# A change to a kernel

A Trainium2 kernel in raw Bass. Each change is traced through the code before it is run; then its result is given, and at the end why.

## The inputs

From the reference program:

~~~python
D_MODEL = 2048
BATCH = 1
SEQ = 512
DEPTH = 1
DEC_BATCH = 8
DEC_SEQ = 1
PAST_LEN = 4096
PAGE_SIZE = 128
D_HG = D_MODEL // 2
D_NSA = D_MODEL - D_HG
HG_DK = 128
HG_DV = 128
HG_HEADS = D_HG // HG_DK
HG_CHUNK = 32
NSA_DH = 64
NSA_HEADS = D_NSA // NSA_DH
NSA_KV_HEADS = 4
NSA_GROUP = NSA_HEADS // NSA_KV_HEADS
KV_DIM = NSA_KV_HEADS * NSA_DH
CMP_L = 32
CMP_D = 16
CMP_R = CMP_L // CMP_D
CMP_HID = 2 * NSA_DH
SLC_L = 64
N_SEL = 16
WINDOW = 512
SLC_QBLK = 16
WIN_QBLK = 128
D_IN = 4 * D_HG + 2 * D_NSA + 6 * KV_DIM + 3 * NSA_HEADS
ALPHA = (2.0 * DEPTH) ** 0.25
BETA = (8.0 * DEPTH) ** -0.25
LN_EPS = 1e-5
RMS_EPS = 1e-6
FORCED_SCORE = 1e4
kernel_name = 'hymba_hgrn2_nsa_decode_step'
_drawn_inputs = setup_inputs
def setup_inputs(seed: int = 0) -> dict:
    key = jax.random.key(seed)
    ks = jax.random.split(key, 16)
    nrm = jax.random.normal
    f32 = jnp.float32
    n_pages = PAST_LEN // PAGE_SIZE
    n_pool = (DEC_BATCH * n_pages * 5) // 4
    win_buf = min(WINDOW, PAST_LEN)
    x_prompt = nrm(ks[0], (BATCH, SEQ, D_MODEL), f32)
    x_sample = nrm(ks[1], (DEC_BATCH, DEC_SEQ, D_MODEL), f32)
    cache_kv = nrm(ks[2], (DEPTH, n_pool, PAGE_SIZE, 4, NSA_KV_HEADS, NSA_DH), f32)
    cache_win = nrm(ks[3], (DEPTH, DEC_BATCH, win_buf, 2, NSA_KV_HEADS, NSA_DH), f32)
    state_hgrn = 0.5 * nrm(ks[4], (DEPTH, DEC_BATCH, HG_HEADS, HG_DK, HG_DV), f32)
    page_table = jax.random.permutation(ks[5], n_pool)[:DEC_BATCH * n_pages].reshape(DEC_BATCH, n_pages).astype(jnp.int32)
    w_in = nrm(ks[6], (DEPTH, D_MODEL, D_IN), f32) * D_MODEL ** -0.5
    hg_lb = nrm(ks[7], (DEPTH + 1, D_HG), f32)
    hg_norm_g = 1.0 + 0.02 * nrm(ks[8], (DEPTH, D_HG), f32)
    cmp_w1 = nrm(ks[9], (DEPTH, 2, CMP_L, NSA_DH, CMP_HID), f32) * (CMP_L * NSA_DH) ** -0.5
    cmp_w2 = nrm(ks[10], (DEPTH, 2, CMP_HID, NSA_DH), f32) * CMP_HID ** -0.5
    cmp_pe = 0.5 * nrm(ks[11], (DEPTH, 2, CMP_L, NSA_DH), f32)
    w_out = nrm(ks[12], (DEPTH, D_MODEL, D_MODEL), f32) * (BETA * D_MODEL ** -0.5)
    ln_g = 1.0 + 0.02 * nrm(ks[13], (DEPTH, D_MODEL), f32)
    ln_b = 0.02 * nrm(ks[14], (DEPTH, D_MODEL), f32)
    return {'x_prompt': x_prompt, 'x_sample': x_sample, 'cache_kv': cache_kv, 'cache_win': cache_win,
            'state_hgrn': state_hgrn, 'page_table': page_table, 'w_in': w_in, 'hg_lb': hg_lb,
            'hg_norm_g': hg_norm_g, 'cmp_w1': cmp_w1, 'cmp_w2': cmp_w2, 'cmp_pe': cmp_pe,
            'w_out': w_out, 'ln_g': ln_g, 'ln_b': ln_b}
def setup_inputs(seed=0):
    import zlib
    import numpy as np
    out = dict(_drawn_inputs(seed))
    spreads = {}
    factors = {'cache_kv': 7.487, 'hg_norm_g': 8.0, 'ln_g': 2.755, 'ln_b': 2.788}
    for name, (base, spread) in spreads.items():
        noise = np.random.default_rng([zlib.crc32(name.encode()), seed]).standard_normal(out[name].shape)
        drawn = base * np.exp(spread * noise) if base else spread * noise
        out[name] = jnp.asarray(drawn.astype(out[name].dtype))
    for name, factor in factors.items():
        out[name] = (out[name] * factor).astype(out[name].dtype)
    return out
~~~

## The kernel

This version passes the check below. Parts that the changes do not touch are left out, as marked.

~~~python
from contextlib import ExitStack
import numpy as np
import concourse.bass as bass
from concourse import mybir
F32 = mybir.dt.float32
I32 = mybir.dt.int32
U32 = mybir.dt.uint32
ALU = mybir.AluOpType
ACT = mybir.ActivationFunctionType
AX_X = mybir.AxisListType.X
P = 128
D = 2048
KT = D // P
SEQ = 512
NB = 8
# ... lines 16 to 18 left out
HG = 8
KVH, G, DH = 4, 4, 64
CL, CD = 32, 16
SL = 64
NSEL = 16
PAST, PAGE, NPAGE = 4096, 128, 32
NSUB = PAST // CD
NCMP = NSUB - 1
PSUB = SEQ // CD
PCMP = PSUB - 1
NBLK = PAST // SL
WIN = 512
LEVELS = (64, 32, 16, 8, 4, 2, 1)
NLEV = len(LEVELS) + 1
SCALE = DH ** -0.5
# ... lines 34 to 41 left out
C_ID, C_ONE, C_CAUS = 0, 128, 256
C_SLOT = 384
C_EXP = C_SLOT + NBLK
C_HALF = C_EXP + 32
# ... lines 46 to 53 stand in the diff
L_CM = L_RST + SEQ
L_N = L_CM + NQT * 32
def _constants():
    c = np.zeros((P, C_N), np.float32)
    r = np.arange(P)
    c[:, C_ID:C_ID + P] = np.eye(P)
    c[:, C_ONE:C_ONE + P] = 1.0
    c[:, C_CAUS:C_CAUS + P] = np.where(r[None, :] <= r[:, None], 0.0, NEG)
# ... lines 62 to 75 stand in the diff
    return c
def _prompt_constants():
    c = np.zeros((P, L_N), np.float32)
    r = np.arange(P)
# ... lines 80 to 89 left out
def _semaphores(nc, ctx, prefix=""):
# ... lines 91 to 94 left out
    def sem(name):
        made.append(nc.alloc_semaphore(prefix + name))
        return made[-1]
# ... lines 98 to 107 left out
def hgrn_phase(nc, io, keep):
    const, masks, oT = keep["const"], keep["masks"], keep["oT"]
    cst = lambda a, n: const[:, a:a + n]
    ident, ones = cst(C_ID, P), cst(C_ONE, P)
    with ExitStack() as ctx:
        sb = lambda name, shape, dt=F32: ctx.enter_context(nc.sbuf_tensor(name, shape, dt))
        ps = lambda name, shape: ctx.enter_context(nc.psum_tensor(name, shape, F32))
        sem = _semaphores(nc, ctx)
# ... lines 116 to 121 left out
        hp = sb("hp", [P, 4])
        en, ep = sb("en", [P, T]), sb("ep", [P, T])
        fT, kT = sb("fT", [P, T]), sb("kT", [P, T])
        logf, A = sb("logf", [P, SEQ]), sb("A", [P, SEQ])
        EA, kd = sb("EA", [P, SEQ]), sb("kd", [P, SEQ])
        qA = sb("qA", [P, SEQ])
        X = [sb(f"X{L}", [P, SEQ]) for L in LEVELS]
# ... lines 129 to 137 left out
        pO = ps("pO", [P, 512])
        pM = ps("pM", [P, NQT, P])
        x_in, par_in, pgp_in = [sem(f"x_in{a}") for a in range(4)], sem("par_in"), sem("pgp_in")
# ... lines 141 to 156 left out
        after = leads.after
# ... lines 158 to 327 left out
        def _(act):
# ... lines 329 to 360 left out
            def norm(h):
                after(act, ms, h + 1)
                nc.scalar.activation(rs[:, 0:SEQ].rearrange("p (a b) -> p a b", a=4), lev[:, 0:4, :], ACT.Ln,
                                     scale=1.0 / P, bias=const[:, C_EPS:C_EPS + 1]).then_inc(lnm, 1)
                nc.scalar.activation(rs[:, SEQ:T], lev[:, 4, 0:NB], ACT.Ln,
                                     scale=1.0 / P, bias=const[:, C_EPS:C_EPS + 1]).then_inc(lnm, 1)
# ... lines 367 to 391 left out
        def _(v):
# ... lines 393 to 409 left out
            def gates(h):
                nc.vector.tensor_copy(hp[:, 0:2].unsqueeze(2), lbx[:, 3:5, bass.ds(h, 1)])
                nc.vector.tensor_copy(hp[:, 2:3], normg[:, bass.ds(h, 1)]).then_inc(hp_ready, 1)
                after(v, exps, h + 1)
                after(v, hp_ready, h + 1)
                nc.vector.tensor_scalar(fT[:], en[:], hp[:, 1:2], hp[:, 0:1], ALU.mult, ALU.add).then_inc(fk1, 1)
                nc.vector.tensor_scalar(kT[:], ep[:], hp[:, 1:2], None, ALU.mult).then_inc(fk, 1)
                after(v, lf, h + 1)
                nc.vector.tensor_tensor_scan(A[:], masks[:, L_RST:L_RST + SEQ], logf[:], 0.0,
                                             ALU.mult, ALU.add).then_inc(scan, 1)
                after(v, scan, h + 1)
                A4, kd4 = (t[:].rearrange("p (c t) -> p c t", c=NQT) for t in (A, kd))
                nc.vector.tensor_tensor(kd4, A4[:, :, P - 1:P].to_broadcast([P, NQT, P]), A4,
                                        ALU.subtract).then_inc(dlast, 1)
                for n, L in enumerate(LEVELS):
                    a, x = halves(A[:], L), halves(X[n][:], L)
                    mid = a[:, :, 0, L - 1:L].to_broadcast([P, SEQ // (2 * L), L])
                    nc.vector.tensor_tensor(x[:, :, 0, :], mid, a[:, :, 0, :], ALU.subtract)
                    nc.vector.tensor_tensor(x[:, :, 1, :], a[:, :, 1, :], mid, ALU.subtract).then_inc(dlev, 1)
# ... lines 429 to 493 left out
class Chain:
    def __init__(self, eng, sem, i, n, plain=None):
        self.eng, self.sem, self.start, self.n, self.k, self.plain = eng, sem, i * n, n, 0, plain
    def __call__(self, instruction, before_plain=False):
        instruction.then_inc(self.sem, 1)
        self.k += 1
        self.eng.wait_ge(self.sem, self.start + self.k)
        if before_plain:
            self.plain(self.eng)
    def end(self):
        assert self.k == self.n, self.k
def need(eng, sem, n):
    if n > 0:
        eng.wait_ge(sem, n)
# ... lines 508 to 514 stand in the diff
    HEAD = NKV + 2
    order = [4 * HG + KV0 + s for s in range(NKV)] + [4 * HG + BG0, 4 * HG]
# ... lines 517 to 523 left out
    for i in range(STEPS):
# ... lines 525 to 528 left out
        done = {}
# ... lines 530 to 533 left out
    with ExitStack() as ctx:
        sb = lambda name, shape, dt=F32: ctx.enter_context(nc.sbuf_tensor(name, shape, dt))
        ps = lambda name, shape: ctx.enter_context(nc.psum_tensor(name, shape, F32))
        sem = _semaphores(nc, ctx, "m_")
# ... lines 538 to 554 left out
        PTc = flat[0:32, 3072:4096].rearrange("p (a n) -> p a n", a=2)
        flat = PT[:].rearrange("p b a n -> p (b a n)")
        sg, hs = (flat[:, a:a + 8 * PCMP].rearrange("p (a h n) -> p a h n", a=2, h=KVH) for a in (2048, 2304))
# ... lines 558 to 560 left out
        pS = [ps(f"mpS{n}", [P, 2, 512]) for n in range(2)]
        pT, pO = ps("mpT", [P, 512]), ps("mpO", [P, 512])
# ... lines 563 to 569 stand in the diff
        pe_a, pe_v, pv, th_r, ng_r, fin = sem("pe_a"), sem("pe_v"), sem("pv"), sem("th_r"), sem("ng_r"), sem("fin")
# ... lines 571 to 623 left out
        def _(pe):
# ... lines 625 to 636 left out
            def page_rows():
                pe.wait_ge(pag_w, 1)
                nc.tensor.transpose(pS[1][:, 1, 400:400 + 2 * NB], pagw.rearrange("p g s -> p (g s)"),
                                    ident[0:2 * NB, 0:2 * NB]).then_inc(pag_t, 1)
# ... lines 641 to 650 left out
            def biases():
                pe.wait_ge(par_in, 48)
# ... lines 653 to 657 left out
                mm.then_inc(bias, 1)
            def hidden(kind):
                if kind == 0:
                    pe.wait_ge(xc, 4 * KVH)
                    pe.wait_ge(bias_r, 1)
                out = pS[1][:, 1, 0:256].rearrange("p (a h n) -> p a h n", a=2, h=KVH)
                for n in range(CL // 2):
                    r, jp = divmod(n, CD // 2)
                    mm = nc.tensor.matmul(out[:, kind, :, 0:PCMP], w1[:, kind, n, :], XT[:, kind, :, jp, r:r + PCMP],
                                          start=(n == 0), stop=(n == CL // 2 - 1))
# ... lines 668 to 679 stand in the diff
                mm.then_inc(kct, 1)
            def scores(U):
# ... lines 682 to 689 left out
                for qr in range(NQT) if br is None else (qt,):
                    for par in range(2):
                        rows = slice(par * DH, (par + 1) * DH)
                        if br is None:
                            out, keys = pS[U % 2][:, par, 32 * qr:32 * qr + PCMP], kcT[rows, hp, :]
                        else:
                            n = (qt + 1) * P
                            out, keys = pS[U % 2][:, par, 0:n], Kr[rows, 2 * br + hp, 0:n]
# ... lines 698 to 749 left out
            for t in range(SLOTS):
# ... lines 751 to 762 left out
                U = t - LAG_V
# ... lines 764 to 766 left out
        def _(act):
# ... lines 768 to 776 left out
            def gates():
                act.wait_ge(turned, NKV + 1)
                nc.scalar.activation(gN[:].rearrange("p c n -> p (c n)"), pT[:], ACT.Sigmoid).then_inc(bg_s, 1)
                act.wait_ge(evac, NKV + 1)
                for n in range(3):
                    nc.scalar.activation(gS[0:16, n, :], bgT[32 * n:32 * n + 16, SEQ:T], ACT.Sigmoid)
            def hidden():
                act.wait_ge(hid, 2)
                out = pS[1][:, 1, 0:256].rearrange("p (a h n) -> p a h n", a=2, h=KVH)
                for kind in range(2):
                    nc.scalar.activation(sg[:, kind], out[:, kind, :, 0:PCMP], ACT.Sigmoid,
                                         bias=hb[:, kind:kind + 1]).then_inc(hsig, 1)
            def exps(U):
# ... lines 790 to 796 left out
                for par in range(2):
                    ins = nc.scalar.activation(Pb[U % 3][:, par, 0:n], pS[U % 2][:, par, 0:n], ACT.Exp,
                                               bias=nm[U % 2][:, par:par + 1], scale=SCALE,
# ... lines 800 to 810 left out
            def bend(i):
                act.wait_ge(evac, ng_strip(i) + 1)
                need(act, ng_r, i)
                nc.scalar.activation(th[:], ng[i % 2][:], ACT.Tanh, scale=0.5).then_inc(th_r, 1)
            act.sem_inc(evac, 4)
            for s in range(4, HEAD):
                if s == 10:
                    act.wait_ge(bias_r, 1)
# ... lines 819 to 833 left out
        def _(pool):
            for n in range(2 * KVH):
                par = n % 2
                pool.wait_ge(evac, n // 2 + 1)
                rows = (home(n // 2)[par * DH:(par + 1) * DH, 0:SEQ].rearrange("p (n j a) -> p a j n", j=CD // 2, a=2))
# ... lines 839 to 849 stand in the diff
                for par in range(2):
                    if br is None:
                        nc.gpsimd.tensor_tensor(cs[:, par], cs[:, par],
                                                crd[:, par, :].unsqueeze(2).to_broadcast([P, NQT, 32]),
# ... lines 854 to 858 left out
            def page(r):
# ... lines 860 to 863 left out
                pool.indirect_dma_start(
                    out=X1[:, r, :], out_offset=None, in_=pairs,
                    in_offset=bass.IndirectOffsetOnAxis(ap=row[:, 1, r:r + 1], axis=0)).then_inc(keep["x_in1"][r // 8], 16)
# ... lines 867 to 874 left out
        def _(v):
            V = nc.vector
            cm = keep["masks"][:, L_CM:L_CM + NQT * 32].rearrange("p (q n) -> p q n", q=NQT)
            V.tensor_scalar(cneg[:], cm, -NEG, NEG, ALU.mult, ALU.add).then_inc(cn, 1)
# ... lines 879 to 968 left out
            for s in range(NKV):
                copy_rows(s)
                if s == 2:
                    v.wait_ge(pag_t, 1)
                    V.tensor_scalar(pagf, pS[1][:, 1, 400:400 + 2 * NB], 2.0 * PAGE, const[:, C_SUB:C_SUB + 1],
                                    ALU.mult, ALU.add).then_inc(pag_f, 1)
                    v.wait_ge(pag_f, 1)
                    V.scalar_tensor_tensor(row[:], const[:, C_SLOT:C_SLOT + CD].unsqueeze(1).to_broadcast(
                        [P, 2 * NB, CD]), 2.0, pagf.unsqueeze(2).to_broadcast([P, 2 * NB, CD]), ALU.mult,
                        ALU.add).then_inc(row_r, 1)
                if s == 5:
                    V.tensor_copy(keep["ksS"][:], Kr[:, 0:2, SEQ:T])
                if s == 4:
                    v.wait_ge(bias, 1)
                    V.tensor_copy(hb[:], pS[1][:, 1, 0:2]).then_inc(bias_r, 1)
# ... lines 984 to 989 left out
            for t in range(SLOTS):
# ... lines 991 to 1001 left out
                if u == 2 and i:
# ... lines 1003 to 1010 stand in the diff
    RUN = (KVH + 1) * DH
# ... lines 1012 to 1014 left out
    ident = const[:, C_ID:C_ID + P]
    cache = io["cache"]
    with ExitStack() as ctx:
        sb = lambda name, shape, dt=F32: ctx.enter_context(nc.sbuf_tensor(name, shape, dt))
        ps = lambda name, shape: ctx.enter_context(nc.psum_tensor(name, shape, F32))
        sem = _semaphores(nc, ctx, "d_")
        X = [sb("Xr0", [P, CD, 2 * KVH * DH]), keep["X1"]]
        XT = [sb(f"XT{n}", [P, CD // 2, KVH, HSUB + 1]) for n in range(2)]
        hs2 = sb("hs2", [P, 2, KVH, HSUB])
        hs = [hs2[:, n] for n in range(2)]
        kcT, vc = sb("kcT", [P, 2, NSUB]), sb("vc", [P, 2, KVH * DH])
        KV, Vg = sb("KV", [P, 2, KVH, RUN]), sb("Vg", [P, NT, KVH, DH])
# ... lines 1027 to 1041 stand in the diff
        rb = sb("rb", [KVH, NB, NBLK])
        rhs = sb("rhs", [KVH, 2, KVH, NT])
        gi = [sb(f"gi{n}", [P, KVH * NT], I32) for n in range(2)]
        row = keep["row"]
        pages = pg[0:KVH, 0:NB * NPAGE].bitcast(I32)
        tb = [ps(f"dtb{n}", [P, 512]) for n in range(2)]
        pH = [ps(f"dpH{n}", [P, 512]) for n in range(2)]
        pK, pO = ps("dpK", [P, 512]), ps("dpO", [P, 512])
        pS = ps("dpS", [P, 1024])
# ... lines 1051 to 1055 left out
        yq = Vg[0:NB].rearrange("p t h d -> p (t h d)").rearrange("p (q n) -> p q n", q=NQ4)
        ys = KgT[0:NB, 0, 0:512]
        flat = hs2[:].rearrange("p a h n -> p (a h n)")
# ... lines 1059 to 1064 stand in the diff
        g_in, v_r, kn_r = sem("g_in"), sem("v_r"), sem("kn_r")
        tr, ev = [sem("tr0"), sem("tr1")], [sem("ev0"), sem("ev1")]
        hid, sgm, hs_r = ([sem(f"{n}{b}") for b in range(2)] for n in ("hid", "sgm", "hs"))
        k2, k2_e = sem("k2"), sem("k2_e")
        init, bchain, cchain = (sem(n) for n in ("init", "bchain", "cchain"))
        q_r, cs, nm_c, e_c, pn_r, ptc_e, pv_c, acc_r = (
            sem(n) for n in ("q_r", "cs", "nm_c", "e_c", "pn_r", "ptc_e", "pv_c", "acc_r"))
        imp_r, imp, sc_r, rhs_r, ix, gi_r = (sem(n) for n in ("imp_r", "imp", "sc_r", "rhs_r", "ix", "gi_r"))
        ss, nm_s, e_s, sw, nm_w, e_w = (sem(n) for n in ("ss", "nm_s", "e_s", "sw", "nm_w", "e_w"))
        pts_e, ptw_e, pv_s, pv_w, om_r, c_done = (sem(n) for n in ("pts_e", "ptw_e", "pv_s", "pv_w", "om_r", "c_done"))
        wo_in = [sem("wo_in0"), sem("wo_in1")]
        z_in, gb_in, y_out = sem("z_in"), sem("gb_in"), sem("y_out")
        mm_r, yp_r, yq_r, ys_r, add_r, adds_r = (sem(n) for n in ("mm", "yp", "yq", "ys", "add", "adds"))
        st_r, mv_r, ln_r, rs_r, cg_r, z_r = (sem(n) for n in ("st", "mv", "lnv", "rs", "cg", "z"))
        block = ctx.enter_context(nc.Block())
        PIECES = {
            (0, 3): "second", (1, 3): "second", (2, 3): "second", (3, 3): "second",
            (0, 1): "queries", (0, 5): "scores", (0, 8): "weights", (0, 10): "turned", (0, 11): "sums",
# ... lines 1083 to 1091 stand in the diff
            if name == "second":
# ... lines 1093 to 1226 left out
        def _(pe):
# ... lines 1228 to 1242 left out
            def product(p, g, n):
                if p >= NB:
# ... lines 1245 to 1250 stand in the diff
                    if g >= 2:
# ... lines 1252 to 1280 left out
            def second(which):
                g, b = which
                pe.wait_ge(hs_r[g % 2], 2 * b + g // 2 + 1)
# ... lines 1284 to 1293 stand in the diff
                                              start=True, stop=True)
# ... lines 1295 to 1302 stand in the diff
                pe.wait_ge(q_r, b + 1)
                scores_of(b, pK[:, 256:512], kcT, NCMP).then_inc(cs, 1)
            def turned(b):
                pe.wait_ge(pn_r, b + 1)
# ... lines 1307 to 1318 stand in the diff
                pe.wait_ge(sc_r, b + 1)
                for nt in range(2):
                    n = min(P, NCMP - nt * P)
# ... lines 1322 to 1331 left out
            def keys(q, par):
# ... lines 1333 to 1347 left out
            def chosen_scores(b):
# ... lines 1349 to 1353 left out
                scores_of(b, pS, KgT, NSLC - 512, 512).then_inc(ss, 1)
# ... lines 1355 to 1361 left out
            def newest_scores(b):
                for hp in range(2):
                    turned_in((f"NEWEST{hp}", b))
# ... lines 1365 to 1375 stand in the diff
                pe.wait_ge(v_r, 4 * b + 4)
                pe.wait_ge(new_in, 16 * b + 16)
# ... lines 1378 to 1406 stand in the diff
                "product": product, "turn": turn, "end": lambda p, g: None, "second": second, "scores": scores,
                "turned": turned, "sums": sums, "values": values, "rows": rows,
# ... lines 1409 to 1415 stand in the diff
                if i == 3 * NQT + 2:
# ... lines 1417 to 1422 left out
        def empty(eng, g, b, u):
# ... lines 1424 to 1430 left out
            if u < 2:
                need(eng, hid[g % 2], 2 * b + g // 2)
                if g >= 2:
                    rows = slice(n * DH, (n + 1) * DH)
                    copy(XT[g % 2][rows, :, :, HSUB:HSUB + 1], XT[g % 2][rows, :, :, 0:1]).then_inc(edge[n], 1)
# ... lines 1436 to 1463 left out
        def _(act):
            A = nc.scalar.activation
            def end(p, g):
                if p >= NB:
                    return
                act.wait_ge(hid[g % 2], 2 * p + g // 2 + 1)
                need(act, k2_e, 4 * p + g - 1)
                A(hs[g % 2].rearrange("p a n -> p (a n)"), pH[g % 2][:], ACT.Sigmoid,
# ... lines 1472 to 1486 stand in the diff
                need(act, ys_r, i)
                for q in range(NQ4):
                    ins = A(yq[:, q, :], pS[32 * q:32 * q + NB, 0:512], ACT.Copy)
                ins.then_inc(yq_r, 1)
            def root(n, t, m):
                act.wait_ge(mv_r, n + 1)
# ... lines 1493 to 1499 stand in the diff
                "product": lambda p, g, n: None, "turn": lambda g, b, u: empty(nc.scalar, g, b, u), "end": end,
                "scores": scores, "SCORES": chosen_scores, "WSCORES": newest_scores, **key_pieces(nc.scalar)})
# ... lines 1502 to 1511 left out
        def _(v):
            V = nc.vector
            chains = {}
            def end(p, g):
                if p >= NB:
                    add(4 * (p - NB) + g)
                    return
                v.wait_ge(sgm[g % 2], 2 * p + g // 2 + 1)
                h = hs[g % 2].rearrange("p a n -> p (a n)")
                V.scalar_tensor_tensor(h, pH[g % 2][:], hb[:, g % 2:g % 2 + 1], h, ALU.add,
                                       ALU.mult).then_inc(hs_r[g % 2], 1)
            def second(which):
# ... lines 1524 to 1526 left out
                if g % 2 == 0:
                    V.tensor_copy(kcT[:, :, half * HSUB:(half + 1) * HSUB],
# ... lines 1529 to 1546 stand in the diff
                v.wait_ge(e_c, b + 1)
                c(V.reciprocal(col[:, 2:3], col[:, 2:3]))
                V.tensor_scalar(pn[:, 1:1 + NCMP], pc[:, 0:NCMP], col[:, 2:3], None, ALU.mult).then_inc(pn_r, 1)
                v.wait_ge(pn_r, b + 1)
                c(V.tensor_reduce(i4[:], pn[:, 0:4 * NBLK].rearrange("p (j a) -> p j a", a=4), AX_X, ALU.add))
                V.tensor_tensor(i16[:].unsqueeze(2), i4[:].unsqueeze(2),
                                pn[:, 4:4 + 4 * NBLK].rearrange("p (j a) -> p j a", a=4)[:, :, 0:1],
                                ALU.add).then_inc(imp_r, 1)
# ... lines 1555 to 1562 stand in the diff
                c = chains["b", b]
                v.wait_ge(imp, b + 1)
                V.tensor_copy(sc[:, 1:NBLK - 1], pK[0:KVH, 1:NBLK - 1]).then_inc(sc_r, 1)
# ... lines 1566 to 1576 left out
            def weigh(b):
                v.wait_ge(pv_c, b + 1)
                V.tensor_scalar(acc[b % 2][:], pK[0:R, 0:256], gS[:, 0, b:b + 1], None, ALU.mult).then_inc(acc_r, 1)
# ... lines 1580 to 1594 left out
            def rows(b):
# ... lines 1596 to 1598 left out
                V.tensor_tensor(gi[b % 2][:], pK[:, 256:256 + KVH * NT], const[:, C_ROW:C_ROW + KVH * NT],
                                ALU.add).then_inc(gi_r, 1)
            def quarter(q, empty_quarter):
                def do(b):
                    v.wait_ge(g_in, 512 * b + 128 * (q + 1))
                    need(v, pv_s, b)
                    if q < 3:
                        V.tensor_copy(Vg[:, 2 * q:2 * q + 2], KV[:, :, :, RUN - DH:RUN]).then_inc(v_r, 1)
                    else:
                        V.tensor_copy(Vg[:, NT - 2], KV[:, 0, :, RUN - DH:RUN])
                        V.tensor_copy(Vg[0:SL, NT - 1], KV[0:SL, 1, :, RUN - DH:RUN]).then_inc(v_r, 1)
                        need(v, sw, b)
                        V.tensor_copy(KgT[:, :, NSLC - 1:NSLC], keep["ksS"][:, :, b:b + 1]).then_inc(kn_r, 1)
                    empty_quarter(b)
                return do
            def quarters():
# ... lines 1615 to 1670 stand in the diff
                v.wait_ge(added, n)
                V.bn_stats(stats[0:m, t, c, :], part).then_inc(st_r, 1)
            def add(i):
# ... lines 1674 to 1678 left out
            def add_rows(i):
# ... lines 1680 to 1683 left out
                V.tensor_reduce(ys, yq.rearrange("p q n -> p n q"), AX_X, ALU.add).then_inc(ys_r, 1)
                v.wait_ge(ys_r, i + 1)
                join(NQT, c, NB, ys, adds_r, i + 1)
            def norm(n, t, m):
# ... lines 1688 to 1694 left out
                V.scalar_tensor_tensor(z[t][0:m], z[t][0:m], mv[0:m, t, 3:4], gb[0:m, 1], ALU.mult,
                                       ALU.add).then_inc(z_r, 1)
            v.wait_ge(pages_in, 16)
            r3 = rb[:].rearrange("p b (g a) -> p (b g) a", a=2)
            for a in range(2):
# ... lines 1700 to 1706 stand in the diff
                "product": lambda p, g, n: None, "turn": lambda g, b, u: empty(V, g, b, u), "end": end,
# ... lines 1708 to 1714 stand in the diff
            add_rows(0)
            for t in range(2):
                add(3 * NQT + t)
# ... lines 1718 to 1726 left out
def build(nc, io):
    with ExitStack() as ctx:
        def tile(stack, name, shape, dt=F32):
            keep[name] = stack.enter_context(nc.sbuf_tensor(name, shape, dt))
            return keep[name]
        keep = {}
        tile(ctx, "const", [P, C_N])
        tile(ctx, "oT", [P, KT, T])
        tile(ctx, "gS", [16, 3, NB])
        tile(ctx, "qS", [P, NQ, NB])
# ... lines 1737 to 1743 stand in the diff
        tile(ctx, "ksS", [P, 2, NB])
        tile(ctx, "xT", [P, KT, T])
        keep["X1"] = keep["xT"][:].rearrange("p k t -> p (k t)")[:, 0:CD * 2 * KVH * DH].rearrange(
            "p (r e) -> p r e", r=CD)
        keep["x_in1"] = [nc.alloc_semaphore(f"x_in1_kept{n}") for n in range(2)]
        ctx.callback(lambda: nc.clear_and_free_semaphores(keep["x_in1"]))
# ... lines 1750 to 1819 left out
~~~

## The check

Each version is built for the chip and then run in the instruction-level simulator with its race detector on. The run must end, and the outputs must be finite and agree with the reference within bounds. A version can fail by a data race, a semaphore race, a deadlock, NaN or inf, wrong values, a read of memory that it has not written, or a refusal by the build. The simulator fills memory that was never written with NaN and refuses most reads of bytes that still belong to an earlier tile. The race detector takes semaphore waits and drains, with what follows from them, as order. Queue order serves between TensorE's matmuls and transposes, except in the row-tile case below; on another engine it does not order a compute instruction's write after an earlier compute instruction's read, whatever the distance. It also counts as data races, when nothing orders them, two engines on one PSUM bank and 32-partition quadrant, reads included; two matmuls from different row tiles of one tiling mode into one bank and quadrant; and two Pool instructions in which different Q7 cores both read or both write the same 16 partitions, the cores being counted from each operand's start partition. A wait on an engine's compute instruction covers its earlier compute instructions. Most reads of SBUF or PSUM bytes last written under another tensor's name are refused, padding included.

## Change 1, to the kernel above

~~~diff
--- before.py
+++ after.py
@@ -46,8 +46,9 @@
 C_ROW = C_HALF + 256
 C_GRP = C_ROW + 64
 C_BD = C_GRP + 4
-C_OWN = C_BD + 8
-C_EPS = C_OWN + 256
+C_FOLD = C_BD + 8
+C_SEL = C_FOLD + 16
+C_EPS = C_SEL + 40
 C_SUB = C_EPS + 2
 C_N = C_SUB + 1
 L_LEV, L_RST = 0, NLEV * 128
@@ -62,14 +63,17 @@
     c[:, C_SLOT:C_SLOT + NBLK] = np.arange(NBLK)
     for h in range(KVH):
         c[h, C_EXP + 8 * h:C_EXP + 8 * h + 8] = 16.0
-        c[4 * h:4 * h + 4, C_GRP + h] = 1.0
-        c[4 * h:4 * h + 4, C_OWN + DH * h:C_OWN + DH * h + DH] = 1.0
+        a = 32 * (h // 2) + G * (h % 2)
+        c[a:a + G, C_GRP + h] = 1.0
+        c[G * h + np.arange(G), C_SEL + a + np.arange(G)] = 1.0
         for kind in range(2):
             a = C_ROW + (kind * KVH + h) * 8
             c[:, a:a + 8] = (16 * (r % SL) + 4 * (2 + kind) + h)[:, None]
     c[:, C_HALF:C_HALF + P] = (r < SL)
     c[:, C_HALF + P:C_HALF + 2 * P] = (r >= SL)
     c[:NB, C_BD:C_BD + NB] = np.eye(NB)
+    for q in range(4):
+        c[32 * q:32 * q + KVH * G, C_FOLD:C_FOLD + KVH * G] = np.eye(KVH * G)
     c[:, C_SUB] = 2 * CD * (r % (PAGE // CD))
     c[:, C_EPS] = RMS_EPS
     c[:, C_EPS + 1] = LN_EPS
@@ -508,7 +512,7 @@
 def middle_phase(nc, io, keep):
     const, oT, gS, qS, ngS = (keep[n] for n in ("const", "oT", "gS", "qS", "ngS"))
     xT, w = keep["xT"], keep["w"]
-    w1, w2p, w2v, hb = keep["w1"], keep["w2p"], keep["w2v"], keep["hb"]
+    w1, w2v, hb = keep["w1"], keep["w2v"], keep["hb"]
     ident = const[:, C_ID:C_ID + P]
     STEPS, NU = 2 * G, 1 + 2 * NQT
     SLOTS, LAG_T, LAG_V = STEPS * NU + 3, 2, 3
@@ -563,7 +567,7 @@
         w_in, par_in, proj, evac = [sem("w_in0"), sem("w_in1")], sem("par_in"), sem("proj"), sem("evac")
         turned, copied, new_c, bg_s = sem("turned"), sem("copied"), sem("new_c"), sem("bg_s")
         rows_out, new_out = sem("rows_out"), sem("new_out")
-        xc, w2z, w2s, bias, bias_r = sem("xc"), sem("w2z"), sem("w2s"), sem("bias"), sem("bias_r")
+        xc, bias, bias_r = sem("xc"), sem("bias"), sem("bias_r")
         hid, hsig, hs_r, kct, kc_r = sem("hid"), sem("hsig"), sem("hs_r"), sem("kct"), sem("kc_r")
         s_p, m_d, m_x, nm_r, p_e = sem("s_p"), sem("m_d"), sem("m_x"), sem("nm_r"), sem("p_e")
         c_w, rd_a, rd_r, sc_r, pt = sem("c_w"), sem("rd_a"), sem("rd_r"), sem("sc_r"), sem("pt")
@@ -668,12 +672,11 @@
                 mm.then_inc(hid, 1)
             def compressed():
                 pe.wait_ge(hs_r, 2)
-                pe.wait_ge(w2s, 2)
                 out = pS[1][:, 1]
-                for hp in range(2):
-                    for par in range(2):
-                        nc.tensor.matmul(out[:, hp * 32:hp * 32 + PCMP], w2p[:, par, :], hs[:, 0, 2 * hp + par, :],
-                                         start=(par == 0), stop=(par == 1))
+                for par in range(2):
+                    nc.tensor.matmul(out[par * DH:(par + 1) * DH, 0:64].rearrange("p (a n) -> p a n", a=2)[:, :, 0:PCMP],
+                                     w2v[:, 0, :], hs[:, 0].rearrange("p (a b) n -> p a b n", b=2)[:, :, par, :],
+                                     start=True, stop=True)
                 for h in range(KVH):
                     mm = nc.tensor.matmul(out[0:PCMP, 64 + h * DH:64 + (h + 1) * DH], hs[:, 1, h, :], w2v[:, 1, :],
                                           start=True, stop=True)
@@ -839,11 +842,6 @@
                 for a in range(2):
                     nc.gpsimd.tensor_copy(XT[a * DH:(a + 1) * DH, n // KVH, n % KVH], rows[:, a]).then_inc(xc, 1)
                     pool.wait_ge(xc, 2 * n + a + 1)
-            nc.gpsimd.memset(w2p[:], 0.0).then_inc(w2z, 1)
-            pool.wait_ge(w2z, 1)
-            pool.wait_ge(par_in, 48)
-            for par in range(2):
-                nc.gpsimd.tensor_copy(w2p[:, par, par * DH:(par + 1) * DH], w2v[:, 0, :]).then_inc(w2s, 1)
             def scale(U):
                 i, hp, g, br, qt = unit(U)
                 pool.wait_ge(rd_r, U + 1)
@@ -1003,8 +1001,8 @@
                     finish(i - 1)
 def decode_output_phase(nc, io, keep):
     const, oT, gS, qS, ngS = (keep[n] for n in ("const", "oT", "gS", "qS", "ngS"))
-    w1, w2p, w2v, hb = (keep[n] for n in ("w1", "w2p", "w2v", "hb"))
-    R = KVH * G
+    w1, w2v, hb = (keep[n] for n in ("w1", "w2v", "hb"))
+    R, RS = KVH * G, 32 + 2 * G
     NSLC = (NSEL - 1) * SL + 1
     NT = NSEL // 2
     HSUB, HP = NSUB // 2, NPAGE // 2
@@ -1027,15 +1025,15 @@
         Wt = sb("Wt", [P, WIN // P, 2 * KVH * DH])
         KgT = sb("KgT", [P, 2, NT * P])
         KwT = KgT[:, :, WIN:2 * WIN]
-        qbd = [sb(f"qbd{n}", [P, 2, R]) for n in range(2)]
-        pg, pn = sb("pg", [R, NT * P]), sb("pn", [R, 260])
+        qbd = [sb(f"qbd{n}", [P, 2, 2 * G]) for n in range(2)]
+        pg, pn = sb("pg", [RS, NT * P]), sb("pn", [RS, 260])
         pw = pg[:, 0:WIN]
         PTc, PTg, PTw = sb("PTcd", [P, 2, R]), sb("PTg", [P, NT, R]), sb("PTw", [P, WIN // P, R])
-        col = sb("col", [R, 16])
-        acc, om = [sb(f"acc{n}", [R, KVH * DH]) for n in range(2)], sb("om", [R, KVH * DH])
-        pc = om
-        ohs = sb("ohs", [P, 2, G])
-        i4, i16 = sb("i4", [R, NBLK]), sb("i16", [R, NBLK])
+        col = sb("col", [RS, 16])
+        gP = sb("gP", [RS, 2, NB])
+        acc, om = [sb(f"acc{n}", [R, KVH * DH]) for n in range(2)], sb("om", [P, KVH * DH])
+        pc = om[0:RS]
+        i4, i16 = sb("i4", [RS, NBLK]), sb("i16", [RS, NBLK])
         sc, sc2 = sb("sc", [KVH, NBLK]), i4[0:KVH]
         top8, idx8 = sb("top8", [KVH, NSEL]), sb("idx8", [KVH, NSEL], U32)
         idxf, base = sb("idxf", [KVH, NSEL]), sb("base", [KVH, NSEL])
@@ -1059,6 +1057,7 @@
         stats = flat[:, 0:5 * NC * 6].rearrange("p (t c s) -> p t c s", t=5, c=NC)
         mv = flat[:, 128:148].rearrange("p (t s) -> p t s", t=5)
         pages_in, rb_r = sem("pages_in"), sem("rb_r")
+        gp, gp_r, ps_r, pw_r = sem("gp"), sem("gp_r"), sem("ps_r"), sem("pw_r")
         x_in = [[sem("x_in0a"), sem("x_in0b")], keep["x_in1"]]
         edge = [sem("edge0"), sem("edge1")]
         w_in, w_out, new_in = sem("w_in"), sem("w_out"), sem("new_in")
@@ -1083,9 +1082,9 @@
             (0, 12): "first", (0, 13): "values", (0, 14): "slots", (0, 15): "acc", (1, 0): "bases", (1, 2): "rows",
             (2, 4): "keys0", (2, 6): "keys0odd", (3, 4): "keys1", (3, 6): "keys1odd",
             (0, 4): "KEYS2", (0, 6): "KEYS2ODD", (1, 4): "KEYS3", (1, 6): "KEYS3ODD",
-            (1, 8): "SCORES", (1, 12): "TURNED", (1, 15): "VALUES",
-            (2, 0): "NEWEST0", (2, 2): "NEWEST1", (2, 7): "WSCORES",
-            (2, 11): "WTURNED", (2, 12): "GATES", (2, 13): "WVALUES", (2, 15): "SUM", (3, 8): "DONE",
+            (1, 8): "SCORES", (1, 10): "SCALE", (1, 12): "TURNED", (1, 15): "VALUES",
+            (2, 0): "NEWEST0", (2, 2): "NEWEST1", (2, 7): "WSCORES", (2, 9): "WSCALE",
+            (2, 11): "WTURNED", (2, 13): "WVALUES", (2, 15): "SUM", (3, 8): "DONE",
         }
         def piece(p, g, n):
             name = PIECES.get((g, n))
@@ -1245,6 +1244,8 @@
                     output(4 * (p - NB) + g, n)
                     return
                 if n == 0:
+                    if (p, g) == (0, 1):
+                        pe.wait_ge(gp_r, 1)
                     for u in (6, 7):
                         bank, k = place[(g, p, u)]
                         pe.wait_ge(ev[bank], k + 1)
@@ -1284,10 +1285,10 @@
                 need(pe, k2_e, 4 * b + g)
                 need(pe, gi_r, b)
                 if g % 2 == 0:
-                    for hp in range(2):
-                        for par in range(2):
-                            mm = nc.tensor.matmul(pK[:, hp * HSUB:(hp + 1) * HSUB], w2p[:, par, :],
-                                                  hs[g % 2][:, 2 * hp + par, :], start=(par == 0), stop=(par == 1))
+                    for par in range(2):
+                        mm = nc.tensor.matmul(pK[par * DH:(par + 1) * DH, 0:2 * HSUB], w2v[:, 0, :],
+                                              hs[g % 2].rearrange("p (a b) n -> p a b n", b=2)[:, :, par, :],
+                                              start=True, stop=True)
                 else:
                     for h in range(KVH):
                         mm = nc.tensor.matmul(pK[:, h * DH:(h + 1) * DH], hs[g % 2][:, h, :], w2v[:, 1, :],
@@ -1295,8 +1296,8 @@
                 mm.then_inc(k2, 1)
             def scores_of(b, out, keys, n, a=0):
                 for hp in range(2):
-                    mm = nc.tensor.matmul(out[0:R, a:a + n], qbd[b % 2][:, hp, :], keys[:, hp, a:a + n],
-                                          start=(hp == 0), stop=(hp == 1))
+                    mm = nc.tensor.matmul(out[32 * hp:32 * hp + 2 * G, a:a + n], qbd[b % 2][:, hp, :],
+                                          keys[:, hp, a:a + n], start=True, stop=True)
                 return mm
             def scores(b):
                 pe.wait_ge(k2_e, 4 * b + 4)
@@ -1307,12 +1308,12 @@
                 bank = free(("turned", b))
                 for nt in range(2):
                     n = min(P, NCMP - nt * P)
-                    mm = nc.tensor.transpose(tb[bank][0:n, nt * R:(nt + 1) * R], pn[:, 1 + nt * P:1 + nt * P + n],
-                                             ident[0:R, 0:R])
+                    mm = nc.tensor.transpose(tb[bank][0:n, nt * 64:nt * 64 + RS], pn[:, 1 + nt * P:1 + nt * P + n],
+                                             ident[0:RS, 0:RS])
                 mm.then_inc(tr[bank], 1)
             def sums(b):
                 pe.wait_ge(imp_r, b + 1)
-                nc.tensor.matmul(pK[0:KVH, 0:NBLK], const[0:R, C_GRP:C_GRP + KVH], i16[:],
+                nc.tensor.matmul(pK[0:KVH, 0:NBLK], const[0:RS, C_GRP:C_GRP + KVH], i16[:],
                                  start=True, stop=True).then_inc(imp, 1)
             def values(b):
                 pe.wait_ge(ptc_e, b + 1)
@@ -1365,11 +1366,12 @@
                 pe.wait_ge(e_s, b + 1)
                 scores_of(b, pS, KwT, WIN).then_inc(sw, 1)
             def chosen_turned(b):
-                pe.wait_ge(e_s, b + 1)
+                pe.wait_ge(ps_r, b + 1)
                 bank = free(("TURNED", b))
                 for t in range(NT):
                     n = min(P, NSLC - t * P)
-                    mm = nc.tensor.transpose(tb[bank][0:n, t * R:(t + 1) * R], pg[:, t * P:t * P + n], ident[0:R, 0:R])
+                    mm = nc.tensor.transpose(tb[bank][0:n, t * 64:t * 64 + RS], pg[:, t * P:t * P + n],
+                                             ident[0:RS, 0:RS])
                 mm.then_inc(tr[bank], 1)
             def chosen_values(b):
                 pe.wait_ge(pts_e, b + 1)
@@ -1378,29 +1380,33 @@
                 need(pe, om_r, b)
                 for t in range(NT):
                     n = min(P, NSLC - t * P)
-                    mm = nc.tensor.matmul(pO[0:R, 0:256], PTg[0:n, t, :], Vg[0:n, t].rearrange("p h d -> p (h d)"),
-                                          start=(t == 0), stop=(t == NT - 1))
+                    q = t % 4
+                    mm = nc.tensor.matmul(pO[32 * q:32 * q + R, 0:256], PTg[0:n, t, :],
+                                          Vg[0:n, t].rearrange("p h d -> p (h d)"), start=(t < 4), stop=False)
                 mm.then_inc(pv_s, 1)
             def newest_turned(b):
-                pe.wait_ge(e_w, b + 1)
+                pe.wait_ge(pw_r, b + 1)
                 bank = free(("WTURNED", b))
                 for t in range(WIN // P):
-                    mm = nc.tensor.transpose(tb[bank][:, t * R:(t + 1) * R], pw[:, t * P:(t + 1) * P], ident[0:R, 0:R])
+                    mm = nc.tensor.transpose(tb[bank][:, t * 64:t * 64 + RS], pw[:, t * P:(t + 1) * P],
+                                             ident[0:RS, 0:RS])
                 mm.then_inc(tr[bank], 1)
             def newest_values(b):
                 pe.wait_ge(ptw_e, b + 1)
                 for t in range(WIN // P):
-                    mm = nc.tensor.matmul(pO[0:R, 256:512], PTw[:, t, :], Wt[:, t, 256:512],
-                                          start=(t == 0), stop=(t == WIN // P - 1))
+                    mm = nc.tensor.matmul(pO[32 * t:32 * t + R, 0:256], PTw[:, t, :], Wt[:, t, 256:512],
+                                          start=False, stop=True)
                 mm.then_inc(pv_w, 1)
             def done(b):
                 pe.wait_ge(om_r, b + 1)
                 bank = free(("DONE", b))
                 for hp in range(2):
-                    mm = nc.tensor.transpose(tb[bank][:, hp * R:(hp + 1) * R], om[:, hp * P:(hp + 1) * P],
-                                             ident[0:R, 0:R])
+                    mm = nc.tensor.matmul(tb[bank][:, hp * R:(hp + 1) * R], om[:, hp * P:(hp + 1) * P],
+                                          const[:, C_FOLD:C_FOLD + R], start=True, stop=True)
                 mm.then_inc(tr[bank], 1)
-            pe.wait_ge(init, 6)
+            nc.tensor.matmul(pH[1][0:RS, 0:3 * NB], const[0:R, C_SEL:C_SEL + RS], gS[:].rearrange("p n b -> p (n b)"),
+                             start=True, stop=True).then_inc(gp, 1)
+            pe.wait_ge(init, 9)
             for u in range(8):
                 turn(0, 0, u)
             program(pe, {
@@ -1409,7 +1415,7 @@
                 **{QUARTERS[q][par]: keys(q, par) for q in range(4) for par in range(2)}, "SCORES": chosen_scores, "NEWEST0": lambda b: newest(b, 0),
                 "NEWEST1": lambda b: newest(b, 1), "WSCORES": newest_scores, "TURNED": chosen_turned,
                 "VALUES": chosen_values, "WTURNED": newest_turned, "WVALUES": newest_values, "DONE": done})
-            pe.wait_ge(c_done, NB)
+            pe.wait_ge(c_done, 4 * NB)
             for i in range(2 * NQT, 4 * NQT):
                 if i == 3 * NQT:
                     output_rows(0)
@@ -1472,15 +1478,15 @@
                   bias=hb[:, g % 2:g % 2 + 1]).then_inc(sgm[g % 2], 1)
             def scores(b):
                 act.wait_ge(nm_c, b + 1)
-                A(pc[:, 0:NCMP], pK[0:R, 256:256 + NCMP], ACT.Exp, bias=col[:, 1:2], scale=SCALE,
+                A(pc[:, 0:NCMP], pK[0:RS, 256:256 + NCMP], ACT.Exp, bias=col[:, 1:2], scale=SCALE,
                   accum_out=col[:, 2:3]).then_inc(e_c, 1)
             def chosen_scores(b):
                 act.wait_ge(nm_s, b + 1)
-                A(pg[:, 0:NSLC], pS[0:R, 0:NSLC], ACT.Exp, bias=col[:, 4:5], scale=SCALE,
+                A(pg[:, 0:NSLC], pS[0:RS, 0:NSLC], ACT.Exp, bias=col[:, 4:5], scale=SCALE,
                   accum_out=col[:, 5:6]).then_inc(e_s, 1)
             def newest_scores(b):
                 act.wait_ge(nm_w, b + 1)
-                A(pw[:], pS[0:R, 0:WIN], ACT.Exp, bias=col[:, 8:9], scale=SCALE,
+                A(pw[:], pS[0:RS, 0:WIN], ACT.Exp, bias=col[:, 8:9], scale=SCALE,
                   accum_out=col[:, 9:10]).then_inc(e_w, 1)
             def gather(i):
                 act.wait_ge(yp_r, i + 1)
@@ -1493,7 +1499,7 @@
                 A(mv[0:m, t, 2:3], mv[0:m, t, 1:2], ACT.Ln, bias=const[0:m, C_EPS + 1:C_EPS + 2]).then_inc(ln_r, 1)
                 act.wait_ge(ln_r, n + 1)
                 A(mv[0:m, t, 3:4], mv[0:m, t, 2:3], ACT.Exp, scale=-0.5).then_inc(rs_r, 1)
-            act.wait_ge(init, 6)
+            act.wait_ge(init, 9)
             for u in range(8):
                 empty(nc.scalar, 0, 0, u)
             program(act, {
@@ -1529,18 +1535,22 @@
                                   pK[:, 0:2 * HSUB].rearrange("p (a n) -> p a n", a=2)).then_inc(k2_e, 1)
                 else:
                     V.tensor_copy(vc[:, half, :], pK[:, 0:KVH * DH]).then_inc(k2_e, 1)
+            def packed(t):
+                return t.rearrange("p t (h r) -> p t h r", h=2)
+            def picked(bank, n, t, m):
+                return tb[bank][0:n, t * 64:(t + m) * 64].rearrange("p (t h r) -> p t h r", h=2, r=32)[:, :, :, 0:2 * G]
             def queries(b):
                 for hp in range(2):
                     for par in range(2):
                         rows = slice(par * DH, (par + 1) * DH)
-                        a = hp * 2 * G + par * G
+                        a = par * G
                         ins = V.tensor_copy(qbd[b % 2][rows, hp, a:a + G].unsqueeze(2),
                                             qS[rows, hp * G:(hp + 1) * G, b:b + 1])
                 ins.then_inc(q_r, 1)
             def scores(b):
                 c = chains["b", b] = Chain(v, bchain, b, 12)
                 v.wait_ge(cs, b + 1)
-                c(V.tensor_reduce(col[:, 0:1], pK[0:R, 256:256 + NCMP], AX_X, ALU.max))
+                c(V.tensor_reduce(col[:, 0:1], pK[0:RS, 256:256 + NCMP], AX_X, ALU.max))
                 V.tensor_scalar(col[:, 1:2], col[:, 0:1], -SCALE, None, ALU.mult).then_inc(nm_c, 1)
             def weights(b):
                 c = chains["b", b]
@@ -1555,8 +1565,8 @@
             def turned(b):
                 bank, k = place["turned", b]
                 v.wait_ge(tr[bank], k + 1)
-                V.tensor_copy(PTc[:, 0, :], tb[bank][:, 0:R])
-                V.tensor_copy(PTc[0:NCMP - P, 1, :], tb[bank][0:NCMP - P, R:2 * R]).then_inc(ptc_e, 1)
+                V.tensor_copy(packed(PTc[:, 0:1]), picked(bank, P, 0, 1))
+                V.tensor_copy(packed(PTc[0:NCMP - P, 1:2]), picked(bank, NCMP - P, 1, 1)).then_inc(ptc_e, 1)
                 v.wait_ge(ptc_e, b + 1)
                 v.sem_inc(ev[bank], 1)
             def sums(b):
@@ -1615,56 +1625,58 @@
                 of = key_pieces(V)
                 return {**of, **{QUARTERS[q][0]: quarter(q, of[QUARTERS[q][0]]) for q in range(4)}}
             def chosen_scores(b):
-                c = chains["c", b] = Chain(v, cchain, b, 10)
+                c = chains["c", b] = Chain(v, cchain, b, 7)
                 v.wait_ge(ss, b + 1)
-                c(V.tensor_reduce(col[:, 3:4], pS[0:R, 0:NSLC], AX_X, ALU.max))
+                c(V.tensor_reduce(col[:, 3:4], pS[0:RS, 0:NSLC], AX_X, ALU.max))
                 V.tensor_scalar(col[:, 4:5], col[:, 3:4], -SCALE, None, ALU.mult).then_inc(nm_s, 1)
             def newest_scores(b):
                 c = chains["c", b]
                 v.wait_ge(sw, b + 1)
-                c(V.tensor_reduce(col[:, 7:8], pS[0:R, 0:WIN], AX_X, ALU.max))
+                c(V.tensor_reduce(col[:, 7:8], pS[0:RS, 0:WIN], AX_X, ALU.max))
                 V.tensor_scalar(col[:, 8:9], col[:, 7:8], -SCALE, None, ALU.mult).then_inc(nm_w, 1)
             def chosen_turned(b):
                 bank, k = place["TURNED", b]
                 v.wait_ge(tr[bank], k + 1)
-                V.tensor_copy(PTg[:, 0:NT - 1, :], tb[bank][:, 0:(NT - 1) * R].rearrange("p (t r) -> p t r", r=R))
-                V.tensor_copy(PTg[0:SL + 1, NT - 1, :], tb[bank][0:SL + 1, (NT - 1) * R:NT * R]).then_inc(pts_e, 1)
+                V.tensor_copy(packed(PTg[:, 0:NT - 1]), picked(bank, P, 0, NT - 1))
+                V.tensor_copy(packed(PTg[0:SL + 1, NT - 1:NT]), picked(bank, SL + 1, NT - 1, 1)).then_inc(pts_e, 1)
                 v.wait_ge(pts_e, b + 1)
                 v.sem_inc(ev[bank], 1)
             def newest_turned(b):
                 bank, k = place["WTURNED", b]
                 v.wait_ge(tr[bank], k + 1)
-                V.tensor_copy(PTw[:], tb[bank][:, 0:WIN // P * R].rearrange("p (t r) -> p t r", r=R)).then_inc(ptw_e, 1)
+                V.tensor_copy(packed(PTw[:]), picked(bank, P, 0, WIN // P)).then_inc(ptw_e, 1)
                 v.wait_ge(ptw_e, b + 1)
                 v.sem_inc(ev[bank], 1)
-            def gates(b):
+            def chosen_scaled(b):
                 c = chains["c", b]
                 v.wait_ge(e_s, b + 1)
+                c(V.reciprocal(col[:, 5:6], col[:, 5:6]))
+                c(V.tensor_tensor(col[:, 5:6], col[:, 5:6], gP[:, 0, b:b + 1], ALU.mult))
+                V.tensor_scalar(pg[:, 0:NSLC], pg[:, 0:NSLC], col[:, 5:6], None, ALU.mult).then_inc(ps_r, 1)
+            def newest_scaled(b):
+                c = chains["c", b]
                 v.wait_ge(e_w, b + 1)
-                c(V.reciprocal(col[:, 5:6], col[:, 5:6]))
                 c(V.reciprocal(col[:, 9:10], col[:, 9:10]))
-                c(V.tensor_tensor(col[:, 5:6], col[:, 5:6], gS[:, 1, b:b + 1], ALU.mult))
-                c(V.tensor_tensor(col[:, 9:10], col[:, 9:10], gS[:, 2, b:b + 1], ALU.mult))
+                c(V.tensor_tensor(col[:, 9:10], col[:, 9:10], gP[:, 1, b:b + 1], ALU.mult))
+                V.tensor_scalar(pw, pw, col[:, 9:10], None, ALU.mult).then_inc(pw_r, 1)
             def add_up(b):
                 c = chains["c", b]
                 v.wait_ge(pv_s, b + 1)
                 v.wait_ge(pv_w, b + 1)
-                c(V.scalar_tensor_tensor(om[:], pO[0:R, 0:256], col[:, 5:6], acc[b % 2][:], ALU.mult, ALU.add))
-                c(V.scalar_tensor_tensor(om[:], pO[0:R, 256:512], col[:, 9:10], om[:], ALU.mult, ALU.add))
-                V.tensor_tensor(om[:], om[:], const[0:R, C_OWN:C_OWN + 256], ALU.mult).then_inc(om_r, 1)
+                c(V.tensor_copy(om[:], pO[:, 0:256]))
+                V.tensor_tensor(om[0:R], om[0:R], acc[b % 2][:], ALU.add).then_inc(om_r, 1)
             def done(b):
-                c = chains["c", b]
+                chains["c", b].end()
                 bank, k = place["DONE", b]
                 v.wait_ge(tr[bank], k + 1)
                 for hp in range(2):
-                    a = hp * R + hp * 2 * G
-                    pair = tb[bank][:, a:a + 2 * G].rearrange("p (a g) -> p g a", a=2)
-                    c(V.tensor_reduce(ohs[:, hp, :], pair, AX_X, ALU.add))
+                    for par in range(2):
+                        d, a = slice(par * DH, (par + 1) * DH), hp * R + (2 * hp + par) * G
+                        V.tensor_tensor(oT[d, HG + hp * G:HG + (hp + 1) * G, SEQ + b:SEQ + b + 1],
+                                        tb[bank][d, a:a + G].unsqueeze(2), ngS[d, hp * G:(hp + 1) * G, b:b + 1],
+                                        ALU.mult).then_inc(c_done, 1)
+                v.wait_ge(c_done, 4 * b + 4)
                 v.sem_inc(ev[bank], 1)
-                c.end()
-                V.tensor_tensor(oT[:, HG:2 * HG, SEQ + b:SEQ + b + 1],
-                                ohs[:].rearrange("p a g -> p (a g)").unsqueeze(2),
-                                ngS[:, :, b:b + 1], ALU.mult).then_inc(c_done, 1)
             def join(t, c, m, y, added, n):
                 part = z[t][0:m, c * 512:(c + 1) * 512]
                 V.scalar_tensor_tensor(part, part, ALPHA, y, ALU.mult, ALU.add).then_inc(added, 1)
@@ -1700,7 +1712,13 @@
                 ins = V.tensor_scalar(r3[:, :, a:a + 1], pages.unsqueeze(2), float(PAGE), float(SL * a),
                                       ALU.mult, ALU.add)
             ins.then_inc(rb_r, 1)
-            v.wait_ge(init, 6)
+            V.memset(pS[0:RS, 0:NSLC], 0.0).then_inc(init, 1)
+            V.memset(pK[0:RS, 256:512], 0.0).then_inc(init, 1)
+            V.memset(pO[:, 0:256], 0.0).then_inc(init, 1)
+            v.wait_ge(gp, 1)
+            V.tensor_copy(gP[:].rearrange("p n b -> p (n b)"), pH[1][0:RS, NB:3 * NB]).then_inc(gp_r, 1)
+            v.wait_ge(gp_r, 1)
+            v.wait_ge(init, 9)
             for u in range(8):
                 empty(V, 0, 0, u)
             program(v, {
@@ -1708,7 +1726,8 @@
                 "second": second, "queries": queries, "scores": scores, "weights": weights, "turned": turned,
                 "sums": sums, "first": first, "values": values, "acc": weigh, "slots": slots, "bases": bases,
                 "rows": rows, "SCORES": chosen_scores, "WSCORES": newest_scores, "TURNED": chosen_turned,
-                "WTURNED": newest_turned, "GATES": gates, "SUM": add_up, "DONE": done, **quarters()})
+                "WTURNED": newest_turned, "SCALE": chosen_scaled,
+                "WSCALE": newest_scaled, "SUM": add_up, "DONE": done, **quarters()})
             v.wait_ge(gb_in, 16)
             for i in range(2 * NQT, 3 * NQT):
                 add(i)
@@ -1737,7 +1756,6 @@
         tile(ctx, "ngS", [P, NG, NB])
         tile(ctx, "w1", [P, 2, CL // 2, 2 * DH])
         tile(ctx, "w2v", [P, 2, DH])
-        tile(ctx, "w2p", [P, 2, P])
         tile(ctx, "hb", [P, 2])
         tile(ctx, "pgp", [2 * NB, NPAGE // 2], I32)
         tile(ctx, "row", [P, 2 * NB, CD], I32)
~~~

### Trace

1. Hunks in order.
 - Constants: C_OWN (256 columns) goes; C_FOLD (16) and C_SEL (40) come; C_GRP rows move to 0-7 and 32-39.
 - Middle phase: `w2p`, `w2z`, `w2s` and the Pool memset and copies go; `compressed` writes two 64-partition halves from `w2v`.
 - Decode buffers: RS = 40; `qbd` is [P,2,8]; `pg`, `pn`, `col`, `i4`, `i16` have 40 rows; `om` has 128 rows; `gP` is new; `ohs` goes.
 - Semaphores: `gp`, `gp_r`, `ps_r`, `pw_r` are new; `init` goes 6 to 9, `c_done` 8 to 32, cchain 10 to 7 per b.
 - Pieces: "SCALE" (1,10) and "WSCALE" (2,9) come; "GATES" goes.
 - PE: `second`, `scores_of`, the transposes at stride 64, `pO` quadrants, `done` by C_FOLD.
 - ACT and V: rows 0:RS; V scales `pg` and `pw`, and `done` makes four writes to `oT`.

2. Constants. For h=0..3, `a = 32*(h//2)+G*(h%2)` gives 0, 4, 32, 36. C_SEL column a+3 ends at 39, inside 40. `a` is reused for C_ROW only after both uses. C_FOLD sets rows 32q..32q+15 to an identity, other rows 0. The const tile loses 200 columns, `w2p` and `ohs` go, `qbd` halves, `gP` adds 64 bytes; SBUF use shrinks.

3. Middle compressed keys. `out[par*DH:(par+1)*DH, 0:64]` viewed as 2 x 32 takes 31 columns at 32*hp; rhs is heads 2hp+par, shape [128,2,31]. The old product wrote the same addresses through zero padding. Who orders the load of `w2v`, now that `pe.wait_ge(w2s, 2)` is gone? `biases` has `pe.wait_ge(par_in, 48)` on PE itself, and `hidden` needs `bias_r`, which follows from that matmul; `hs_r` follows `hidden`. Closed. The removed Pool lines leave `xc` waits whole: the loop ends with wait 16 after n=7, a=1. The removed increments of w2s had their waiter removed too.

4. The gate matmul. PE's first instruction writes `pH[1][0:RS, 0:3*NB]` from 16 rows of C_SEL and `gS`, as 40 x 24. V waits `gp` 1, copies columns 8:24 into `gP` (2 x 8), increments `gp_r`. Gates 1 and 2 become gP[:,0] and gP[:,1], as the old `gS[:,1]`, `gS[:,2]`. Can a product overwrite pH[1] first? The g=1 product at p=0 waits `gp_r` 1; g=0 goes with pH[0]. Can V and PE wait on each other? PE's matmul stands before `pe.wait_ge(init, 9)`, and V does its three memsets before waiting `gp`. No cycle. The six earlier `init` increments are in left-out lines; three are added and all three printed waits read 9.

5. Score rows. Row 32hp+4par+g receives `qbd` column 4par+g of plane hp. `queries` fills only rows of its par; the other half must be zero, and that memset is left out, though `init` counted it before. Rows 8-31 are written by no score matmul. Are they read unwritten? pS[0:40,0:961], pK[0:40,256:512] are memset by V before init 9. A start=True matmul clears bits and not data (the Trainium skill's PSUM page), so zeros stay in pS.

6. pK gap rows do not stay zero: `rows` reads `pK[:, 256:256 + KVH * NT]` on all partitions, so its matmul leaves row indices there for b+1. Does that give inf? The exponent is SCALE*(x - max), at most about 0, and the sum is at least about 1; the reciprocal is finite. Then `pn`, `i4`, `i16` in the gap are finite, C_GRP is 0 there, and `picked` takes only `0:2*G` of each 32. Harmless. In pS the gap gives exp(0)=1, sum 961, then times gP = 0.

7. Transposes. Chosen t=7: columns 448..487, inside a 512-column bank; n=961-896=65. `picked(bank,P,0,7)` reads 64t+32h+0..7, the highest being 39 in a group, all written. Last piece reads 65 partitions. `packed` gives column 8h+r = 4*head+g, matching `acc` and `gS` rows. For nt=1 in `turned`, n=127 and NCMP-P=127.

8. Scaling order at b=0. cchain: max 1, SCALE 2 and 3, window max 4, WSCALE 5 and 6, SUM 7; `.end()` finds 7. For b=7 start is 49, last 56. SCALE waits `e_s`, ACT's SCORES stands at (1,8) and its `nm_s` comes from V before; PE `chosen_turned` at (1,12) waits `ps_r`. WSCALE (2,9) waits ACT of (2,7); PE reads at (2,11) after `pw_r`. No cycle. Is `pw` (= pg[:,0:512]) overwritten by ACT while PE still reads `pg`? ACT waits `nm_w`, after `sw`, whose matmuls follow the transposes on PE, and a wait on a compute instruction covers the engine's earlier compute instructions. V's in-place scaling of pg also precedes nm_w. Closed.

9. pO. t=0..3 start in quadrants 0..3; t=4..7 add; the window's t=0..3 add with start=False. Does start in quadrant 1 wipe the bits of quadrant 0? The skill's PSUM page makes the zero region one bank times the written quadrants, so no. K is 128, or 65 at t=7, both from row 0, so no second row tile. Between VALUES and WVALUES the visible PE work goes to tb, pS, pK, pH. The sum over quadrants equals chosen plus window, each scaled beforehand by gate over sum. V reads after `pv_s` and `pv_w`; the next VALUES waits `om_r`. Partitions 16-31 of each quadrant hold the memset zero.

10. `om`. The full copy overwrites the 40 rows that `pc` used; the chain wait separates it from `om[0:R] + acc`. C_FOLD multiplies finite data everywhere. PE waits `om_r`. Is `acc[b%2]`, now read by the unchained last add, rewritten two trips later in safety? V's `done(b)` waits `tr[bank]`, raised after PE waited om_r; that precedes `weigh(b+2)`. ACT's next write of `pc` waits `nm_c`, issued by V after that too.

11. DONE. Output is [128,16] per hp; head 2hp+par takes partitions 64par.. and columns (2hp+par)*4.., so C_OWN is not needed. Each instruction has one PSUM input and one SBUF input. Four increments per b, wait 4b+4 before the bank's release, PE waits 32. Any other wait on `c_done` is in left-out lines.

12. `second`: output [64, 256] per par, rhs [128,2,128], column tiles 0 and 64, full K, 256 columns in one bank. kcT reads hp*128+n, as before. The flat output beside a two-dimensional rhs has the same 256 elements; whether the builder wants equal shapes is not printed. Step 5's residue rests likewise on the unseen memsets of `qbd` and `pn`.

13. Weighing. No ordering, count or arithmetic fault was found. The riskiest new access is the full read `om[:] <- pO[:, 0:256]` over partitions that no matmul names; `V.memset(pO[:, 0:256], 0.0)` before init 9 closes it. Remaining doubt is in unseen builder rules. The forecast is a pass.

Verdict before the run: it passes the check (chance of passing: 77 in 100).

### Result

The version passed the check. It also gave the right result on a Trainium2 chip.

## Why change 1 passed

A near version failed with a data race:

~~~text
PsumBankConflict: PSUM bank conflict (core 0): DVE WRITE(dpS) and the earlier PE WRITE(dpS) both use PSUM bank 7, partitions 0-31, and nothing orders them: the earlier instruction is PE instruction #3328 and engine DVE is only synchronized with PE instructions through #3327.
Prior Instruction I-7184 :  PE Matmult out=[dt.float32@dpS_set+1000:[[1024, 40], [1, 24]]] in=[dt.float32@gS_set:[[24, 16], [1, 24]], dt.float32@const_set+828:[[871, 16], [1, 40]]] start_tensor_calc=True stop_tensor_calc=True tile_size=(32, 64) tile_position=(0, 0)  update:S[d_gp]++1
Current Instruction I-11450 : DVE Memset out=[dt.float32@dpS_set:[[1024, 40], [1, 961]]] mode=Const constant=0  update:S[d_init]++1
~~~

From that version to this one:

~~~diff
--- before.py
+++ after.py
@@ -1245,4 +1245,6 @@
                     return
                 if n == 0:
+                    if (p, g) == (0, 1):
+                        pe.wait_ge(gp_r, 1)
                     for u in (6, 7):
                         bank, k = place[(g, p, u)]
@@ -1403,5 +1405,5 @@
                                           const[:, C_FOLD:C_FOLD + R], start=True, stop=True)
                 mm.then_inc(tr[bank], 1)
-            nc.tensor.matmul(pS[0:RS, 1000:1024], const[0:R, C_SEL:C_SEL + RS], gS[:].rearrange("p n b -> p (n b)"),
+            nc.tensor.matmul(pH[1][0:RS, 0:3 * NB], const[0:R, C_SEL:C_SEL + RS], gS[:].rearrange("p n b -> p (n b)"),
                              start=True, stop=True).then_inc(gp, 1)
             pe.wait_ge(init, 9)
@@ -1715,5 +1717,5 @@
             V.memset(pO[:, 0:256], 0.0).then_inc(init, 1)
             v.wait_ge(gp, 1)
-            V.tensor_copy(gP[:].rearrange("p n b -> p (n b)"), pS[0:RS, 1000 + NB:1024]).then_inc(gp_r, 1)
+            V.tensor_copy(gP[:].rearrange("p n b -> p (n b)"), pH[1][0:RS, NB:3 * NB]).then_inc(gp_r, 1)
             v.wait_ge(gp_r, 1)
             v.wait_ge(init, 9)
~~~

The easiest place to break was the new gate matmul, which PE issues before `pe.wait_ge(init, 9)`, while V zeroes PSUM with nothing ordering it after that matmul. The rule, from the check and from the skill's PSUM page, is that two engines may not be on one PSUM bank and 32-partition quadrant without order, even at different columns.

The near version put the product in `pS[0:RS, 1000:1024]`. V's `V.memset(pS[0:RS, 0:NSLC], 0.0)` covers columns 0 to 960. Columns 512 to 960 lie in the same bank as 1000 to 1023, so the bytes are disjoint but the bank is shared. V waits `gp` only after its memsets. The message names exactly this pair: DVE Memset on `dpS` against PE Matmult #3328, bank 7, partitions 0-31.

This version writes `pH[1][0:RS, 0:3 * NB]`, a tensor that none of the three new memsets touches. V reads it after `v.wait_ge(gp, 1)`. The reused bank then needs protection from the first g=1 product: `if (p, g) == (0, 1):` with `pe.wait_ge(gp_r, 1)` holds PE until V's copy is done. Whether the `ev` waits that follow it would order the copy alone depends on left-out lines (not run).

The trace in hindsight. The forecast was right. Step 4 decided it: the product sits in pH[1], is read after `gp`, and the g=1 product waits `gp_r`. It did not test the bank against V's three memsets, the near version's fault; those touch pS, pK and pO.

Step 6 is false in "exp(0)=1, sum 961, then times gP = 0" for the whole gap: that holds for rows 8-31 of the chosen scores, but the window sum is 512.

Step 12's doubts about the operand shapes and the unseen memsets of `qbd` and `pn` are settled by the pass for the check. Steps 4, 5, 11 and 12 leaned on left-out lines; step 9's claim about intervening PE work covered only visible lines.

To carry over. When a one-off matmul borrows a PSUM bank before the start-up wait, check every unordered memset by bank and quadrant, not by columns, and check that the bank's next matmul waits for the borrower's reader.
